# Two-layer hybrid network: gated feed-forward, three-branch attention, linear recurrence, mLSTM mixers

A Trainium2 kernel in raw Bass, and a series of changes to it. Each change is traced through the code, then its result is given.

Each of two layers runs a gated feed-forward block, a mixer (attention branches, a linear recurrence and an mLSTM) and a second feed-forward block on a residual held in SBUF. The sync queue streams weight chunks into two `raw` slots; the scalar and vector engines split them into high and low parts, and the tensor engine forms each weight product from three matmuls a tile into PSUM banks. In attention, four passes a layer over 16 units go from scores in `bank[u % 4]` through `T`, `PR` and `PT` to sums in `bank[6]` and `bank[7]`, which the vector engine scales and adds into `o_all`. Engines are ordered only by semaphores; a `Signal` computes a wait value as layer times increments per layer, plus an offset for initial increments, plus a count. Dependent vector instructions are ordered by `steps.done`, which waits on `dve_step`, or by a wait on another semaphore.

## The inputs

The reference program's inputs, by name, type and shape:

~~~text
x: float32 [1, 512, 1024]
ffn1_norm: float32 [2, 1024]
ffn1_w1: float32 [2, 1024, 2816]
ffn1_w3: float32 [2, 1024, 2816]
ffn1_w2: float32 [2, 2816, 1024]
mix_norm: float32 [2, 1024]
w_in: float32 [2, 1024, 2848]
nsa_cmp_pos_k: float32 [2, 32, 64]
nsa_cmp_w1_k: float32 [2, 2048, 256]
nsa_cmp_w2_k: float32 [2, 256, 64]
nsa_cmp_pos_v: float32 [2, 32, 64]
nsa_cmp_w1_v: float32 [2, 2048, 256]
nsa_cmp_w2_v: float32 [2, 256, 64]
lru_conv_w: float32 [2, 4, 256]
lru_conv_b: float32 [2, 256]
lru_w_a: float32 [2, 4, 64, 64]
lru_b_a: float32 [2, 4, 64]
lru_w_x: float32 [2, 4, 64, 64]
lru_b_x: float32 [2, 4, 64]
lru_lambda: float32 [2, 256]
ml_b_i: float32 [2, 4]
ml_b_f: float32 [2, 4]
head_norm: float32 [2, 16, 64]
w_out: float32 [2, 1024, 1024]
ffn2_norm: float32 [2, 1024]
ffn2_w1: float32 [2, 1024, 2816]
ffn2_w3: float32 [2, 1024, 2816]
ffn2_w2: float32 [2, 2816, 1024]
final_norm: float32 [1024]
~~~

## The kernel

This version passes the check below. Parts that the changes do not touch are left out, as marked.

~~~python
from contextlib import ExitStack
import concourse.bass as bass
from concourse import mybir
F32 = mybir.dt.float32
F32R = mybir.dt.float32r
ALU = mybir.AluOpType
ACT = mybir.ActivationFunctionType
AX_X = mybir.AxisListType.X
P = 128
LAYERS = 2
S = 512
ST = S // P
DT = 1024 // P
FT = 2816 // P
FH = FT // 2
HD = 64
EPS = 1e-6
HEADS = 8
HPG = 4
NCMP = (S - 32) // 16 + 1
CP = 16
MASKED = 1e33
WIN_TILES = 16
U_Q, U_KC, U_VC, U_KS, U_XR, U_GR, U_QM, U_KM = 0, 4, 5, 6, 8, 10, 12, 14
TM_A, TM_B = 288, 512
UP_W, DOWN_W, TM_W = DT * P, FH * P, TM_A + TM_B
N_UP1, N_DN1, N_WIN, N_TM, N_OUT, N_UP2, N_DN2, N_CHUNKS = 0, 44, 60, 76, 84, 92, 136, 152
class Signal:
    def __init__(self, sem, before, per_layer):
        self.sem, self.before, self.per_layer = sem, before, per_layer
    def at(self, layer, count):
        return layer * self.per_layer + self.before + count
class Steps:
    def __init__(self, eng, sem):
        self.eng, self.sem, self.base, self.n = eng, sem, 0, 0
    def mark(self, ins):
        ins.then_inc(self.sem, 1)
        self.n += 1
        return self.base + self.n
    def done(self, ins):
        return self.eng.wait_ge(self.sem, self.mark(ins))
def build(nc, d, out):
    ctx = ExitStack()
    with ctx:
        enter = ctx.enter_context
        def sb(name, shape, dt=F32):
            return enter(nc.sbuf_tensor(name, shape, dt))
# ... lines 48 to 75 left out
        def region(size):
            at = (top[0] + 63) // 64 * 64
            top[0] = at + size
            return at
        def at(name, offset, shape, dt=F32):
            return nc.alloc_sbuf_tensor_at(name, shape, dt, offset=offset)
# ... lines 82 to 95 left out
        U = at("U", mix, [P, WIN_TILES, S])
# ... lines 97 to 101 left out
        T = at("T", r1, [P, 2, S])
        PR = at("PR", r1 + 4096, [P, 2, S])
        PT = at("PT", r1 + 8192, [P, 2, S])
# ... lines 105 to 119 left out
        def sm(name, shape, state=[0]):
            n = 4
            for k in shape[1:]:
                n *= k
            t = at(name, small + state[0], shape)
            state[0] += (n + 31) // 32 * 32
            assert state[0] <= SMALL_BYTES
            return t
# ... lines 128 to 132 left out
        cmp_max = sm("cmp_max", [P, 32])
        cmp_sum = sm("cmp_sum", [P, 32])
        n_max = sm("n_max", [P, 16])
        sums = sm("sums", [P, 4, 16])
# ... lines 137 to 146 left out
        bank = [enter(nc.psum_tensor(f"bank{i}", [P, 512], F32)) for i in range(8)]
        def signal(name, per_layer, before=0):
            return Signal(enter(nc.semaphore(name)), before, per_layer)
        consts_loaded = signal("consts_loaded", 0)
        x_loaded = signal("x_loaded", 0)
        pool_consts = signal("pool_consts", 0)
        pool_zero = signal("pool_zero", 0)
        dve_consts = signal("dve_consts", 0)
        w_loaded = [signal(f"w_loaded{s}", 16 * N_CHUNKS // 2) for s in range(2)]
        w_hi_done = signal("w_hi_done", N_CHUNKS)
        w_lo_done = signal("w_lo_done", N_CHUNKS, 2)
        chunk_done = signal("chunk_done", N_CHUNKS, 2)
        resid_ready = signal("resid_ready", 24, 2)
        x_hi_done = signal("x_hi_done", 24, 8)
        x_lo_done = signal("x_lo_done", 24, 8)
        sq_ready = signal("sq_ready", 24, 8)
        sq_added = signal("sq_added", 24, 8 + 2)
        norm_sum = signal("norm_sum", 3)
        mean_ready = signal("mean_ready", 3)
        root_ready = signal("root_ready", 3)
        rstd_ready = signal("rstd_ready", 3)
        g_scaled_done = signal("g_scaled_done", 2 * FT)
        silu_done = signal("silu_done", 2 * FT)
        u_scaled_done = signal("u_scaled_done", 2 * FT)
        hidden_ready = signal("hidden_ready", 2 * FT)
        hidden_hi = signal("hidden_hi", 2 * FT)
        hidden_lo = signal("hidden_lo", 2 * FT)
        u_done = signal("u_done", WIN_TILES)
        rcol_ready = signal("rcol_ready", 1)
        rcol_done = signal("rcol_done", 1)
        tm_taken = signal("tm_taken", 1)
        cmp_w_loaded = [signal(f"cmp_w_loaded{i}", 16) for i in range(2)]
        layer_w_ready = signal("layer_w_ready", 1)
        k_all_ready = signal("k_all_ready", 4)
        zc_ready = [signal(f"zc_ready{i}", 1) for i in range(2)]
        cmp_h_ready = signal("cmp_h_ready", 1)
# ... lines 183 to 208 left out
        lru_ms_done = signal("lru_ms_done", 1)
        lru_root = signal("lru_root", 1)
        lru_normed = signal("lru_normed", 1)
        lru_hi_done = signal("lru_hi_done", 2)
        lru_lo_done = signal("lru_lo_done", 2)
        q_loaded = [signal(f"q_loaded{i}", 64) for i in range(4)]
        att_s_ready = signal("att_s_ready", 64, 16)
        att_scored = signal("att_scored", 64, 4)
        att_exp_done = signal("att_exp_done", 64, 2)
        att_tr_ready = signal("att_tr_ready", 64, 2)
        att_copied = signal("att_copied", 64, 2)
        att_pv_ready = signal("att_pv_ready", 64, 2)
        acc_taken = signal("acc_taken", 4)
        if_t_ready = signal("if_t_ready", 1)
        ml_abs = signal("ml_abs", 1)
        ml_exp = signal("ml_exp", 1)
        ml_arg = signal("ml_arg", 1)
        ml_ln = signal("ml_ln", 1)
        ml_rows = signal("ml_rows", 1)
        ml_cols_ready = signal("ml_cols_ready", 1)
        ml_cols_done = signal("ml_cols_done", 1)
        ml_em = signal("ml_em", 1)
        ml_m_ready = signal("ml_m_ready", 4)
        ml_d_done = signal("ml_d_done", 16, 0)
        ml_e_done = signal("ml_e_done", 16, 0)
        ml_s_ready = signal("ml_s_ready", 16)
        ml_w_done = signal("ml_w_done", 16, 2)
        ml_pv = signal("ml_pv", 16, 2)
        ml_o_done = signal("ml_o_done", 1)
        o_sq_done = signal("o_sq_done", 1)
        o_ms_done = signal("o_ms_done", 1)
        o_root = signal("o_root", 1)
        o_normed = signal("o_normed", 1)
        h_t_ready = signal("h_t_ready", 6)
        h_hi_done = signal("h_hi_done", 6)
        h_lo_done = signal("h_lo_done", 6, 0)
        dve_step = signal("dve_step", 0)
        waits_met = signal("waits_met", 0)
        out_ready = signal("out_ready", 0)
        out_stored = signal("out_stored", 0)
        def wait_alone(eng, sem, value):
            eng.wait_ge(sem, value).then_inc(waits_met.sem, 1)
        block = enter(nc.Block())
        @block.sync
        def _(sp):
            sp.dma_start(resid[:], d["x"]).then_inc(x_loaded.sem, 16)
            def stream(l, n, slot, src):
                sp.wait_ge(w_lo_done.sem, l * N_CHUNKS + n + 1)
                sp.dma_start(raw[slot][:, 0:src.shape[1]], src).then_inc(w_loaded[slot].sem, 16)
            with sp.Fori(0, LAYERS) as l:
                def ffn(up, down, n_up, n_down):
                    with sp.Fori(0, FT) as m:
                        for s in range(2):
                            stream(l, n_up + 2 * m + s, s, up[l, m, s])
                    with sp.Fori(0, DT) as m:
                        for s in range(2):
                            stream(l, n_down + 2 * m + s, s, down[l, m, s])
                ffn(d["up1"], d["down1"], N_UP1, N_DN1)
                with sp.Fori(0, WIN_TILES // 2) as j:
                    for s in range(2):
                        stream(l, N_WIN + 2 * j + s, s, d["w_in"][l, 2 * j + s])
                sp.wait_ge(chunk_done.sem, chunk_done.at(l, N_WIN))
                for i in range(2):
                    sp.dma_start(cmp_w1[i][:], d["cmp_w1"][l, i]).then_inc(cmp_w_loaded[i].sem, 16)
                with sp.Fori(0, DT // 2) as j:
                    for s in range(2):
                        stream(l, N_TM + 2 * j + s, s, d["w_tm"][l, 2 * j + s])
                for s in range(2):
                    stream(l, N_OUT + s, s, d["w_out"][l, s])
                sp.wait_ge(cmp_h_ready.sem, cmp_h_ready.at(l, 1))
                wait_alone(sp, u_done.sem, u_done.at(l, WIN_TILES))
                with sp.Fori(0, 2) as b:
                    with sp.Fori(0, 2) as g:
                        for h in range(HPG):
                            sp.wait_ge(att_s_ready.sem, l * 64 + (b * 2 + g) * 16 + 4 * h + 4)
                            sp.dma_start(q_head[h][:], U[HD * (h % 2):HD * (h % 2) + HD, g * 2 + (U_Q + h // 2), :])\
                              .then_inc(q_loaded[h].sem, 16)
                with sp.Fori(1, DT // 2) as j:
                    for s in range(2):
                        stream(l, N_OUT + 2 * j + s, s, d["w_out"][l, 2 * j + s])
                ffn(d["up2"], d["down2"], N_UP2, N_DN2)
            for m in range(DT):
                sp.wait_ge(out_ready.sem, m + 1)
                sp.dma_start(out[:, m, :], resid[:, m, :]).then_inc(out_stored.sem, 16)
            sp.wait_ge(out_stored.sem, 16 * DT)
        @block.gpsimd
        def _(pool):
            loads = [(gains, "gains"), (head_gain, "head_gain"), (lru_par, "lru_par"), (gate_w, "gate_w"),
                     (cmp_pos, "cmp_pos"), (cmp_w2, "cmp_w2"), (ml_bias, "ml_bias")]
            for t, name in loads:
                pool.dma_start(t[:], d[name]).then_inc(consts_loaded.sem, 16)
            zero = 0
            for t, v in [(ones, 1.0), (ident, 0.0), (halves, 0.0), (causal, 1.0), (cmp_mask, 1.0),
                         (pick, 1.0), (gate_bd, 0.0), (kcT, 0.0), (vc_bd, 0.0)]:
                nc.gpsimd.memset(t[:], v).then_inc(pool_zero.sem, 1)
                zero += 1
            nc.gpsimd.iota(dist[:], pattern=[[-1, S]], base=S - P, channel_multiplier=1,
                           allow_small_or_imprecise_dtypes=True).then_inc(pool_zero.sem, 1)
            nc.gpsimd.iota(cmp_bias[:], pattern=[[0, 2], [P, ST], [0, 4], [-16, 32]], base=-31, channel_multiplier=1,
                           allow_small_or_imprecise_dtypes=True).then_inc(pool_zero.sem, 1)
            for h in range(HEADS):
                nc.gpsimd.memset(neg_slope[:, h:h + 1], -(2.0 ** -(h + 1))).then_inc(pool_zero.sem, 1)
            zero += 2 + HEADS
            pool.wait_ge(pool_zero.sem, zero)
            sel = nc.gpsimd.affine_select
            sel(out=ident[:], in_=ident[:], compare_op=ALU.not_equal, fill=1.0, base=0, pattern=[[-1, P]],
                channel_multiplier=1).then_inc(pool_consts.sem, 1)
            sel(out=causal[:], in_=causal[:], compare_op=ALU.is_ge, fill=0.0, base=0, pattern=[[1, P]],
                channel_multiplier=-1).then_inc(pool_consts.sem, 1)
            sel(out=dist[:], in_=dist[:], compare_op=ALU.is_ge, fill=MASKED, base=S - P, pattern=[[-1, S]],
                channel_multiplier=1).then_inc(pool_consts.sem, 1)
            sel(out=cmp_bias[:], in_=cmp_bias[:], compare_op=ALU.is_ge, fill=MASKED, base=-31,
                pattern=[[0, 2], [P, ST], [0, 4], [-16, 32]], channel_multiplier=1).then_inc(pool_consts.sem, 1)
            sel(out=cmp_mask[:], in_=cmp_mask[:], compare_op=ALU.is_ge, fill=0.0, base=-31,
                pattern=[[P, ST], [-16, 32]], channel_multiplier=1).then_inc(pool_consts.sem, 1)
            sel(out=pick[:], in_=pick[:], compare_op=ALU.is_equal, fill=0.0, base=0, pattern=[[-1, 4], [0, P]],
                channel_multiplier=1).then_inc(pool_consts.sem, 1)
        POOL_CONSTS = 6
        @block.tensor
        def _(pe):
            mm = nc.tensor.matmul
            pe.sem_inc(chunk_done.sem, 2)
            pe.sem_inc(att_s_ready.sem, 16)
            pe.sem_inc(att_tr_ready.sem, 2)
            pe.sem_inc(att_pv_ready.sem, 2)
            pe.sem_inc(ml_pv.sem, 2)
            pe.wait_ge(pool_consts.sem, POOL_CONSTS)
            pe.wait_ge(dve_consts.sem, 1)
            def product(slot, tiles, a_hi, a_lo, k0, dst, first, last, tile_wait=None):
                for k in range(tiles):
                    if tile_wait is not None:
                        tile_wait(k)
                    wh = w_hi[slot][:, k * P:(k + 1) * P]
                    wl = w_lo[slot][:, k * P:(k + 1) * P]
                    mm(dst, wh, a_hi[:, k0 + k, :], start=first and k == 0, stop=False)
                    mm(dst, wh, a_lo[:, k0 + k, :], start=False, stop=False)
                    ins = mm(dst, wl, a_hi[:, k0 + k, :], start=False, stop=last and k == tiles - 1)
                return ins
            with pe.Fori(0, LAYERS) as l:
                def chunk_split(n):
                    pe.wait_ge(w_lo_done.sem, w_lo_done.at(l, n + 1))
                def norm(q):
                    pe.wait_ge(sq_added.sem, sq_added.at(l, 8 * q))
                    mm(bank[6][:, :], ones[:], sumsq[:], start=True, stop=True).then_inc(norm_sum.sem, 1)
                def up(f, n_up, m, first):
                    n = n_up + 2 * m
                    chunk_split(n)
                    pe.wait_ge(g_scaled_done.sem, g_scaled_done.at(l, f * FT + m))
                    wait = (lambda k: pe.wait_ge(x_lo_done.sem, x_lo_done.at(l, (16 * f - 8) + k + 1))) if first else None
                    product(0, DT, x_hi, x_lo, 0, bank[0][:], True, True, wait).then_inc(chunk_done.sem, 1)
                    if first:
                        norm(2 * f)
                    chunk_split(n + 1)
                    pe.wait_ge(u_scaled_done.sem, u_scaled_done.at(l, f * FT + m))
                    product(1, DT, x_hi, x_lo, 0, bank[1][:], True, True).then_inc(chunk_done.sem, 1)
                def down(f, n_down, j):
                    for i in range(2):
                        m = 2 * j + i
                        n = n_down + 2 * m
                        pe.wait_ge(resid_ready.sem, resid_ready.at(l, 16 * f + m - 1))
                        for s in range(2):
                            chunk_split(n + s)
                            pe.wait_ge(hidden_lo.sem, hidden_lo.at(l, f * FT + FH * (s + 1)))
                            product(s, FH, hid_hi, hid_lo, FH * s, bank[4 + i][:], s == 0, s == 1)\
                                .then_inc(chunk_done.sem, 1)
                for f, n_up, n_down in ((0, N_UP1, N_DN1),):
                    up(f, n_up, 0, True)
                    with pe.Fori(1, FT) as m:
                        up(f, n_up, m, False)
                    with pe.Fori(0, DT // 2) as j:
                        down(f, n_down, j)
                def w_in(j, first):
                    for i in range(2):
                        chunk_split(N_WIN + 2 * j + i)
                        if not first:
                            pe.wait_ge(u_done.sem, u_done.at(l, 2 * j + i - 1))
                        wait = (lambda k: pe.wait_ge(x_lo_done.sem, x_lo_done.at(l, k + 1))) if first and i == 0 else None
                        product(i, DT, x_hi, x_lo, 0, bank[2 + i][:], True, True, wait).then_inc(chunk_done.sem, 1)
                        if first and i == 0:
                            norm(1)
# ... lines 389 to 408 left out
                for kv in range(2):
                    pe.wait_ge(cmp_w_loaded[kv].sem, cmp_w_loaded[kv].at(l, 16))
                    pe.wait_ge(zc_ready[kv].sem, zc_ready[kv].at(l, 1))
                    for m in range(2):
                        o = (2 * kv + m) * 64
# ... lines 414 to 465 left out
                for c in range(2):
                    ins = mm(bank[c][:], halves[:], lru[1][:, c, :], start=True, stop=True)
                ins.then_inc(lru_ms_ready.sem, 1)
                wait_alone(pe, ml_rows.sem, ml_rows.at(l, 1))
# ... lines 470 to 500 left out
                with pe.Fori(0, 2) as b:
                    with pe.Fori(0, 2) as g:
                        kv = b * 2 + g
                        def scores(u):
                            h, i = u // ST, u % ST
                            if i == 0:
                                pe.wait_ge(q_loaded[h].sem, l * 64 + kv * 16 + 16)
                            wait_alone(pe, att_scored.sem, l * 64 + kv * 16 + u + 1)
                            w = (i + 1) * P
                            ins = mm(bank[u % 4][:, 0:w], q_head[h][:, i * P:(i + 1) * P], k_all[:, kv, 0:w],
                                     start=True, stop=True)
                            ins.then_inc(att_s_ready.sem, 1)
                        def flip(u):
                            pe.wait_ge(att_exp_done.sem, l * 64 + kv * 16 + u + 3)
                            pe.wait_ge(att_copied.sem, l * 64 + kv * 16 + u + 1)
                            for j in range(u % ST + 1):
                                ins = nc.tensor.transpose(bank[4 + u % 2][:, j * P:(j + 1) * P],
                                                          PR[:, u % 2, j * P:(j + 1) * P], ident[:])
                            ins.then_inc(att_tr_ready.sem, 1)
                        def values(u):
                            pe.wait_ge(att_copied.sem, l * 64 + kv * 16 + u + 3)
                            i = u % ST
                            if u == 0:
                                pe.wait_ge(acc_taken.sem, l * 4 + kv)
                            for j in range(i + 1):
                                ins = mm(bank[6 + u // 8][:, (u % 8) * HD:(u % 8 + 1) * HD],
                                         PT[:, u % 2, j * P:(j + 1) * P], v_all[:, kv, j, :],
                                         start=j == 0, stop=j == i)
                            ins.then_inc(att_pv_ready.sem, 1)
                        for u in range(3):
                            scores(u)
                        for u in range(16):
                            if u + 3 < 16:
                                scores(u + 3)
                            flip(u)
                            if u:
# ... lines 537 to 548 left out
                def w_out(j):
                    for i in range(2):
                        chunk_split(N_OUT + 2 * j + i)
                        pe.wait_ge(resid_ready.sem, resid_ready.at(l, DT + 2 * j + i - 1))
                        product(i, DT, h_hi, h_lo, 0, bank[4 + i][:], True, True).then_inc(chunk_done.sem, 1)
                with pe.Fori(0, DT // 2) as j:
                    w_out(j)
                up(1, N_UP2, 0, True)
                with pe.Fori(1, FT) as m:
                    up(1, N_UP2, m, False)
                with pe.Fori(0, DT // 2) as j:
# ... lines 560 to 563 left out
        def _(act):
            fn = nc.scalar.activation
            act.sem_inc(att_exp_done.sem, 2)
            act.sem_inc(att_copied.sem, 2)
            act.wait_ge(consts_loaded.sem, 16 * CONST_LOADS)
            act.wait_ge(x_loaded.sem, 16)
            def split_hi(l, n, half, slot, width):
                act.wait_ge(w_loaded[slot].sem, w_loaded[slot].at(l, 16 * half + 16))
                act.wait_ge(chunk_done.sem, chunk_done.at(l, n - 1))
                fn(w_hi[slot][:, 0:width], raw[slot][:, 0:width], ACT.Copy).then_inc(w_hi_done.sem, 1)
            def next_hi(l, n, half, s, width):
                split_hi(l, n + 2 + s, half + 1, s, width)
            def norm_input(l, r, m, q):
                g = gains[:, q, bass.ds(m, 1)]
                tile = resid[:, bass.ds(m, 1), :].rearrange("p a s -> p (a s)")
                fn(x_hi[:, bass.ds(m, 1), :].rearrange("p a s -> p (a s)"), tile, ACT.Copy, scale=g)\
                    .then_inc(x_hi_done.sem, 1)
            def square(l, r, m, slot):
                wait_alone(act, sq_added.sem, sq_added.at(l, r + m - 1))
                fn(sq[:, slot, :], resid[:, bass.ds(m, 1), :].rearrange("p a s -> p (a s)"), ACT.Square)\
                    .then_inc(sq_ready.sem, 1)
            def root(l, q):
                act.wait_ge(mean_ready.sem, mean_ready.at(l, q + 1))
                fn(mean_sq[:], mean_sq[:], ACT.Sqrt).then_inc(root_ready.sem, 1)
# ... lines 588 to 590 left out
            with act.Fori(0, LAYERS) as l:
                def up(f, n_up, m, width, first=False):
                    n, half = n_up + 2 * m, n_up // 2 + m
                    next_hi(l, n, half, 0, width)
                    if first:
                        root(l, 2 * f)
                    act.wait_ge(g_scaled_done.sem, g_scaled_done.at(l, f * FT + m + 1))
                    fn(g_silu[:], g_scaled[:], ACT.Silu).then_inc(silu_done.sem, 1)
                    next_hi(l, n, half, 1, width)
                    act.wait_ge(hidden_ready.sem, hidden_ready.at(l, f * FT + m + 1))
                    fn(hid_hi[:, bass.ds(m, 1), :].rearrange("p a s -> p (a s)"), hidden[:], ACT.Copy)\
                        .then_inc(hidden_hi.sem, 1)
# ... lines 603 to 614 left out
                def ffn(f, n_up, n_down, r, q, next_width):
                    up(f, n_up, 0, UP_W, True)
                    nc.scalar.preload_act_table(ACT.Silu)
                    with act.Fori(1, FT - 1) as m:
                        up(f, n_up, m, UP_W)
                    up(f, n_up, FT - 1, DOWN_W)
                    with act.Fori(0, DT // 2 - 1) as j:
                        project(n_down, r, q, j, 2, (DOWN_W, DOWN_W))
                    project(n_down, r, q, DT // 2 - 1, 2, (DOWN_W, next_width))
# ... lines 624 to 705 left out
                with act.Fori(0, 2) as b:
                    with act.Fori(0, 2) as g:
                        pas = l * 64 + (b * 2 + g) * 16
                        def exps(u):
                            act.wait_ge(att_scored.sem, pas + u + 5)
                            act.wait_ge(att_tr_ready.sem, pas + u + 1)
                            w = (u % ST + 1) * P
                            fn(PR[:, u % 2, 0:w], T[:, u % 2, 0:w], ACT.Exp, bias=n_max[:, u:u + 1],
                               accum_out=sums[:, b * 2 + g, u:u + 1]).then_inc(att_exp_done.sem, 1)
                        exps(0)
                        for u in range(16):
# ... lines 717 to 721 left out
                            fn(PT[:, u % 2, 0:w], bank[4 + u % 2][:, 0:w], ACT.Copy).then_inc(att_copied.sem, 1)
                act.wait_ge(acc_taken.sem, acc_taken.at(l, 4))
                fn(o_sq[:], o_all[:].rearrange("p t h d -> p (t h) d"), ACT.Square).then_inc(o_sq_done.sem, 1)
                act.wait_ge(o_ms_done.sem, o_ms_done.at(l, 1))
# ... lines 726 to 735 left out
                    project(N_OUT, DT, 3 * l + 2, j, 1, (UP_W, UP_W))
                ffn(1, N_UP2, N_DN2, 2 * DT, 3 * l + 3, 0)
            root(LAYERS, 0)
        @block.vector
        def _(dve):
            tt, ts, stt = nc.vector.tensor_tensor, nc.vector.tensor_scalar, nc.vector.scalar_tensor_tensor
            steps = Steps(dve, dve_step.sem)
            dve.sem_inc(w_lo_done.sem, 2)
            dve.sem_inc(sq_added.sem, 2)
            dve.sem_inc(resid_ready.sem, 2)
            dve.sem_inc(att_scored.sem, 4)
            dve.sem_inc(ml_w_done.sem, 2)
            dve.wait_ge(consts_loaded.sem, 16 * CONST_LOADS)
            dve.wait_ge(pool_consts.sem, POOL_CONSTS)
            dve.wait_ge(x_loaded.sem, 16)
            nc.vector.memset(halves[0:HD, 0:HD], 1.0)
            nc.vector.memset(halves[HD:P, HD:P], 1.0).then_inc(dve_consts.sem, 1)
            for h in range(HEADS):
                ts(cmp_bias[:, h % 2, :, h // 2, :], cmp_bias[:, h % 2, :, h // 2, :], neg_slope[:, h:h + 1], None, ALU.mult)
            def flat(t, m):
                return t[:, bass.ds(m, 1), :].rearrange("p a s -> p (a s)")
            def split_lo(l, n, slot, width):
                dve.wait_ge(w_hi_done.sem, w_hi_done.at(l, n + 1))
                tt(w_lo[slot][:, 0:width], raw[slot][:, 0:width], w_hi[slot][:, 0:width].bitcast(F32), ALU.subtract)\
                    .then_inc(w_lo_done.sem, 1)
            def norm_low(l, r, m, q):
                dve.wait_ge(x_hi_done.sem, x_hi_done.at(l, r + m + 1))
                stt(flat(x_lo, m), flat(resid, m), gains[:, q, bass.ds(m, 1)], flat(x_hi, m).bitcast(F32),
                    ALU.mult, ALU.subtract).then_inc(x_lo_done.sem, 1)
            def norm_add(l, r, m, slot):
                dve.wait_ge(sq_ready.sem, sq_ready.at(l, r + m + 1))
                dve.wait_ge(sq_added.sem, sq_added.at(l, r + m))
                tt(sumsq[:], sumsq[:], sq[:, slot, :], ALU.add).then_inc(sq_added.sem, 1)
            def norm_finish(l, q):
                dve.wait_ge(norm_sum.sem, norm_sum.at(l, q + 1))
                ts(mean_sq[:], bank[6][:], 1.0 / (DT * P), EPS, ALU.mult, ALU.add).then_inc(mean_ready.sem, 1)
                dve.wait_ge(root_ready.sem, root_ready.at(l, q + 1))
                nc.vector.reciprocal(rstd[:], mean_sq[:]).then_inc(rstd_ready.sem, 1)
                dve.wait_ge(rstd_ready.sem, rstd_ready.at(l, q + 1))
# ... lines 775 to 779 left out
            with dve.Fori(0, LAYERS) as l:
                steps.base, steps.n = l * DVE_STEPS + before, 0
                def up(f, n_up, m, width, first=False):
                    n = n_up + 2 * m
# ... lines 784 to 786 left out
                    dve.wait_ge(chunk_done.sem, chunk_done.at(l, n + 1))
                    tt(g_scaled[:], bank[0][:], rstd[:], ALU.mult).then_inc(g_scaled_done.sem, 1)
                    if not first:
                        split_lo(l, n + 2, 0, width)
                    dve.wait_ge(chunk_done.sem, chunk_done.at(l, n + 2))
                    tt(u_scaled[:], bank[1][:], rstd[:], ALU.mult).then_inc(u_scaled_done.sem, 1)
                    split_lo(l, n + 3, 1, width)
                    dve.wait_ge(silu_done.sem, silu_done.at(l, f * FT + m + 1))
                    dve.wait_ge(u_scaled_done.sem, u_scaled_done.at(l, f * FT + m + 1))
                    tt(hidden[:], g_silu[:], u_scaled[:], ALU.mult).then_inc(hidden_ready.sem, 1)
                    dve.wait_ge(hidden_hi.sem, hidden_hi.at(l, f * FT + m + 1))
                    tt(flat(hid_lo, m), hidden[:], flat(hid_hi, m).bitcast(F32), ALU.subtract)\
                        .then_inc(hidden_lo.sem, 1)
# ... lines 800 to 814 left out
                def ffn(f, n_up, n_down, r, q, next_width):
                    up(f, n_up, 0, UP_W, True)
                    with dve.Fori(1, FT - 1) as m:
                        up(f, n_up, m, UP_W)
                    up(f, n_up, FT - 1, DOWN_W)
                    steps.done(nc.vector.memset(sumsq[:], 0.0)).then_inc(waits_met.sem, 1)
                    with dve.Fori(0, DT // 2 - 1) as j:
                        project(n_down, r, q, j, 2, 0.5, (DOWN_W, DOWN_W))
                    project(n_down, r, q, DT // 2 - 1, 2, 0.5, (DOWN_W, next_width))
# ... lines 824 to 826 left out
                def take_u(m, i, n):
                    dve.wait_ge(chunk_done.sem, chunk_done.at(l, n + 1))
                    tt(flat(U, m), bank[2 + i][:], rstd[:], ALU.mult).then_inc(u_done.sem, 1)
# ... lines 830 to 856 left out
                for c in range(2):
                    par = lru_par[:, l, c, :]
                    steps.done(ts(lru[0][:, c, :], U[:, U_XR + c, :], par[:, 3:4], par[:, 4:5], ALU.mult, ALU.add))
                    for tap in (2, 1, 0):
                        lag = 3 - tap
                        ins = stt(lru[0][:, c, lag:S], U[:, U_XR + c, 0:S - lag], par[:, tap:tap + 1],
                                  lru[0][:, c, lag:S], ALU.mult, ALU.add)
                        if tap:
                            steps.done(ins)
# ... lines 866 to 874 left out
                for half in range(2):
                    dve.wait_ge(cmp_s_ready.sem, cmp_s_ready.at(l, half + 1))
                    ins = stt(T[:, half, :], bank[2 + half][:], HD ** -0.5,
                              cmp_bias[:, half, :, :, :].rearrange("p t h n -> p (t h n)"),
                              ALU.mult, ALU.add)
                steps.done(ins)
                t4 = T[:].rearrange("p a (b n) -> p (a b) n", n=32)
                steps.done(nc.vector.tensor_reduce(cmp_max[:], t4, AX_X, ALU.max))
                tt(t4, t4, wide(cmp_max[:], 32), ALU.subtract).then_inc(cmp_t_done.sem, 1)
                dve.wait_ge(if_t_ready.sem, if_t_ready.at(l, 1))
                ts(rows[0][:], bank[6][0:4, :], ml_bias[:, l, 0:1], None, ALU.add)
                steps.done(ts(rows[1][:], bank[7][0:4, :], ml_bias[:, l, 1:2], None, ALU.add))
                stt(rows[2][:], rows[1][:], -1.0, rows[1][:], ALU.mult, ALU.max).then_inc(ml_abs.sem, 1)
                dve.wait_ge(sp_exp.sem, sp_exp.at(l, 1))
                ts(spt[:, 2, :], spt[:, 1, :], 1.0, None, ALU.add).then_inc(sp_arg.sem, 1)
                dve.wait_ge(ml_exp.sem, ml_exp.at(l, 1))
                ts(rows[3][:], rows[2][:], 1.0, None, ALU.add).then_inc(ml_arg.sem, 1)
                dve.wait_ge(cmp_p_done.sem, cmp_p_done.at(l, 1))
                p4 = PR[:].rearrange("p a (b n) -> p (a b) n", n=32)
                steps.done(nc.vector.tensor_reduce(cmp_sum[:], p4, AX_X, ALU.add))
                for par in range(2):
                    pt4 = PR[:, par, :].rearrange("p (t h n) -> p t h n", t=ST, n=32)
                    ins = tt(pt4, pt4, cmp_mask[:].unsqueeze(2).to_broadcast([P, ST, 4, 32]), ALU.mult)
                ins.then_inc(cmp_pm_done.sem, 1)
                def log1p(e, u, ln, a, b, arg_sem, arg_count, ln_sem, ln_count):
                    dve.wait_ge(arg_sem, arg_count)
                    steps.done(ts(a, u, -1.0, None, ALU.add))
                    steps.done(tt(a, e, a, ALU.subtract))
                    steps.done(nc.vector.reciprocal(b, u))
                    steps.done(tt(a, a, b, ALU.mult))
                    dve.wait_ge(ln_sem, ln_count)
                    steps.done(tt(ln, ln, a, ALU.add))
                log1p(spt[:, 1, :], spt[:, 2, :], spt[:, 3, :], spt[:, 4, :], spt[:, 5, :],
                      sp_arg.sem, sp_arg.at(l, 2), sp_ln.sem, sp_ln.at(l, 1))
                steps.done(ts(spt[:, 4, :], lru_par[:, l, :, 7], -1.0, 0.0, ALU.mult, ALU.max))
                steps.done(tt(spt[:, 4, :], spt[:, 4, :], spt[:, 3, :], ALU.add))
                ts(sp4[:], spt[:, 4, :], 4.0, None, ALU.mult).then_inc(sp_done.sem, 1)
                log1p(rows[2][:], rows[3][:], rows[4][:], rows[5][:], rows[2][:],
# ... lines 913 to 915 left out
                steps.done(nc.vector.memset(rows[5][:], 1.0))
                steps.done(nc.vector.tensor_tensor_scan(rows[2][:], rows[5][:], rows[1][:], 0.0, ALU.mult, ALU.add))
                steps.done(tt(rows[3][:], rows[0][:], rows[2][:], ALU.subtract))
                steps.done(nc.vector.tensor_tensor_scan(rows[4][:], rows[3][:], rows[3][:], 0.0, ALU.max, ALU.max))
                steps.done(tt(rows[5][:], rows[2][:], rows[4][:], ALU.add))
                ts(rows[4][:], rows[4][:], -1.0, None, ALU.mult).then_inc(ml_rows.sem, 1)
                steps.done(nc.vector.reciprocal(cmp_sum[:], cmp_sum[:]))
                c3 = cmp_sum[:].rearrange("p (a t h) -> p a t h", a=2, t=ST)
                g4 = gates[:].rearrange("p t (h a c) -> p a t h c", a=2, c=3)
                dve.wait_ge(tm_taken.sem, tm_taken.at(l, 1))
# ... lines 926 to 933 left out
                tt(lru[2][:], lru[2][:], lru[0][:], ALU.mult)
                steps.done(ts(lru[3][:], lru[1][:], 1.0, None, ALU.add))
                steps.done(nc.vector.reciprocal(lru[3][:], lru[3][:]))
                ts(lru[4][:], lru[1][:], -1.0, 1.0, ALU.mult, ALU.add).then_inc(lru_om.sem, 1)
                dve.wait_ge(lru_om.sem, lru_om.at(l, 1))
                steps.done(tt(lru[4][:], lru[4][:], lru[3][:], ALU.mult))
# ... lines 940 to 944 left out
                for c in range(2):
                    ins = nc.vector.tensor_tensor_scan(lru[3][:, c, :], lru[4][:, c, :], lru[1][:, c, :], 0.0,
                                                       ALU.mult, ALU.add)
                steps.done(ins)
                dve.wait_ge(lru_gelu.sem, lru_gelu.at(l, 1))
# ... lines 950 to 964 left out
                def exponent(n):
                    h, j = n // ST, n % ST
                    if j == 0:
                        dve.wait_ge(ml_m_ready.sem, ml_m_ready.at(l, h + 1))
                    ts(ml_e[:, n % 2, 0:S - j * P], bank[6][:, j * P:S], bcol[:, j, h:h + 1], 0.0, ALU.add, ALU.min)\
                        .then_inc(ml_d_done.sem, 1)
# ... lines 971 to 997 left out
                PASS_STEPS = 16 + 4
                with dve.Fori(0, 2) as b:
                    with dve.Fori(0, 2) as g:
                        kv = b * 2 + g
                        pas = l * 64 + kv * 16
                        steps.base, steps.n = l * DVE_STEPS + before + kv * PASS_STEPS, done_before
                        for u in range(16):
                            h, i = u // ST, u % ST
# ... lines 1006 to 1008 left out
                            steps.done(stt(T[:, u % 2, 0:w], dist[:, S - w:S], neg_slope[:, bass.ds(g * HPG + h, 1)],
                                           bank[u % 4][:, 0:w], ALU.mult, ALU.add))
                            nc.vector.tensor_reduce(n_max[:, u:u + 1], T[:, u % 2, 0:w], AX_X, ALU.max, negate=True)\
                                .then_inc(att_scored.sem, 1)
                        dve.wait_ge(att_exp_done.sem, pas + 18)
                        steps.done(nc.vector.reciprocal(rec[:], sums[:, kv, :]))
                        gv = gates[:].rearrange("p t (h c) -> p c h t", c=3)
                        gv = gv[:, bass.ds(b + 1, 1), bass.ds(g * HPG, HPG), :].rearrange("p a h t -> p (a h) t")
                        steps.done(tt(coef[:].rearrange("p (h t) -> p h t", h=HPG), rec[:].rearrange("p (h t) -> p h t", h=HPG),
                                      gv, ALU.mult))
                        dve.wait_ge(att_pv_ready.sem, pas + 18)
                        for n in range(2):
                            ins = tt(att_o[:, n, :].rearrange("p (u d) -> p u d", u=8),
                                     bank[6 + n][:].rearrange("p (u d) -> p u d", u=8), wide(coef[:, 8 * n:8 * n + 8], HD),
                                     ALU.mult)
                        steps.done(ins)
                        for n in range(2):
                            o = o_all[:].rearrange("p t h d -> p h t d")[:, bass.ds(g * HPG + 2 * n, 2), :, :]
                            ins = tt(o, o, att_o[:, n, :].rearrange("p (h t d) -> p h t d", h=2, t=ST), ALU.add)
                            if n == 0:
                                steps.done(ins)
                        ins.then_inc(acc_taken.sem, 1)
                        dve.wait_ge(acc_taken.sem, l * 4 + kv + 1)
                        assert steps.n == done_before + PASS_STEPS
                steps.base, steps.n = l * DVE_STEPS + before, done_before + 4 * PASS_STEPS
                dve.wait_ge(o_sq_done.sem, o_sq_done.at(l, 1))
                steps.done(nc.vector.tensor_reduce(h_ss[:], o_sq[:], AX_X, ALU.add))
                ts(h_ms[:], h_ss[:], 1.0 / HD, EPS, ALU.mult, ALU.add).then_inc(o_ms_done.sem, 1)
                dve.wait_ge(o_root.sem, o_root.at(l, 1))
                steps.done(nc.vector.reciprocal(h_rs[:], h_ms[:]))
                o3 = o_all[:].rearrange("p t h d -> p (t h) d")
                tt(o3, o3, wide(h_rs[:], HD), ALU.mult).then_inc(o_normed.sem, 1)
                for c in range(2):
                    dve.wait_ge(lru_hi_done.sem, lru_hi_done.at(l, c + 1))
                    tt(h_lo[:, 4 + c, :], lru[2][:, c, :], h_hi[:, 4 + c, :].bitcast(F32), ALU.subtract)\
# ... lines 1044 to 1047 left out
                    stt(h_lo[:, k, :], bank[n % 4][:], head_gain[:, l, k:k + 1], h_hi[:, k, :].bitcast(F32),
                        ALU.mult, ALU.subtract).then_inc(h_lo_done.sem, 1)
                steps.done(nc.vector.memset(sumsq[:], 0.0)).then_inc(waits_met.sem, 1)
                with dve.Fori(0, DT // 2) as j:
                    project(N_OUT, DT, 3 * l + 2, j, 1, 1.0, (UP_W, UP_W))
                ffn(1, N_UP2, N_DN2, 2 * DT, 3 * l + 3, 0)
                assert steps.n == DVE_STEPS, steps.n
            norm_finish(LAYERS, 0)
            for m in range(DT):
                stt(resid[:, m, :], resid[:, m, :], gains[:, 3 * LAYERS, m:m + 1], rstd[:], ALU.mult, ALU.mult)\
                    .then_inc(out_ready.sem, 1)
MIX_BYTES, SMALL_BYTES = 98368, 5120
DVE_STEPS = 144
CONST_LOADS = 7
def wide(ap, n):
    return ap.unsqueeze(len(ap.shape)).to_broadcast([*ap.shape, n])
def block_halves(src, par):
    v = src.rearrange("p (n c two) -> p two c n", two=2, c=8)[:, par, :, :]
    return (slice(0, 8), v[:, :, 0:NCMP]), (slice(8, 16), v[:, :, 1:NCMP + 1])
def kernel(**inputs):
    import numpy as np
    import concourse.bacc as bacc
    from concourse.bass_utils import run_bass_kernel_spmd
    a = {k: np.asarray(v) for k, v in inputs.items()}
    L = LAYERS
    def tiles(w, kt, mt):
        return w.reshape(L, kt, P, mt, P).transpose(0, 3, 2, 1, 4).reshape(L, mt, P, kt * P)
    def down(w):
        w = w.reshape(L, 2, FH, P, DT, P).transpose(0, 4, 1, 3, 2, 5)
        return w.reshape(L, DT, 2, P, FH * P)
    def up(w1, w3):
        return np.stack([tiles(w1, DT, FT), tiles(w3, DT, FT)], axis=2)
    w = a["w_in"]
    fm = np.concatenate([w[:, :, 0:768], w[:, :, 768:896], w[:, :, 1024:1152], w[:, :, 1304:2328]], axis=2)
    tm = np.concatenate([w[:, :, 896:1024], w[:, :, 1152:1280], w[:, :, 1280:1304], w[:, :, 2584:2592],
                         w[:, :, 2328:2584], w[:, :, 2592:2848]], axis=2)
    def cols(v, n):
        return v.reshape(*v.shape[:-1], n, P)
# ... lines 1086 to 1109 left out
    d = {k: nc.dram_tensor(f"{k}_dram", v.shape, F32, kind="ExternalInput").ap() for k, v in arrays.items()}
    out = nc.dram_tensor("out_dram", (P, DT, S), F32, kind="ExternalOutput").ap()
# ... lines 1112 to 1115 left out
~~~

## The check

Each version is built for the chip and then run in the instruction-level simulator with its race detector on. The run must end, and the outputs must be finite and agree with the reference within bounds. A version can fail by a data race (a PSUM bank conflict among them), a semaphore race, a deadlock, NaN or inf, wrong values, a read of memory that it has not written, or a refusal by the build. The simulator fills memory that was never written with NaN and refuses most reads of bytes that still belong to an earlier tile.

## Change 1, to the kernel above

~~~diff
--- before.py
+++ after.py
@@ -165,9 +165,9 @@
         mean_ready = signal("mean_ready", 3)
         root_ready = signal("root_ready", 3)
         rstd_ready = signal("rstd_ready", 3)
-        g_scaled_done = signal("g_scaled_done", 2 * FT)
+        g_scaled_done = signal("g_scaled_done", 2 * FT, 1)
         silu_done = signal("silu_done", 2 * FT)
-        u_scaled_done = signal("u_scaled_done", 2 * FT)
+        u_scaled_done = signal("u_scaled_done", 2 * FT, 1)
         hidden_ready = signal("hidden_ready", 2 * FT)
         hidden_hi = signal("hidden_hi", 2 * FT)
         hidden_lo = signal("hidden_lo", 2 * FT)
@@ -218,7 +218,7 @@
         att_tr_ready = signal("att_tr_ready", 64, 2)
         att_copied = signal("att_copied", 64, 2)
         att_pv_ready = signal("att_pv_ready", 64, 2)
-        acc_taken = signal("acc_taken", 4)
+        acc_taken = signal("acc_taken", 4, 1)
         if_t_ready = signal("if_t_ready", 1)
         ml_abs = signal("ml_abs", 1)
         ml_exp = signal("ml_exp", 1)
@@ -521,7 +521,7 @@
                             pe.wait_ge(att_copied.sem, l * 64 + kv * 16 + u + 3)
                             i = u % ST
                             if u == 0:
-                                pe.wait_ge(acc_taken.sem, l * 4 + kv)
+                                pe.wait_ge(acc_taken.sem, l * 4 + kv + 1)
                             for j in range(i + 1):
                                 ins = mm(bank[6 + u // 8][:, (u % 8) * HD:(u % 8 + 1) * HD],
                                          PT[:, u % 2, j * P:(j + 1) * P], v_all[:, kv, j, :],
@@ -745,6 +745,9 @@
             dve.sem_inc(resid_ready.sem, 2)
             dve.sem_inc(att_scored.sem, 4)
             dve.sem_inc(ml_w_done.sem, 2)
+            dve.sem_inc(g_scaled_done.sem, 1)
+            dve.sem_inc(u_scaled_done.sem, 1)
+            dve.sem_inc(acc_taken.sem, 1)
             dve.wait_ge(consts_loaded.sem, 16 * CONST_LOADS)
             dve.wait_ge(pool_consts.sem, POOL_CONSTS)
             dve.wait_ge(x_loaded.sem, 16)
@@ -1028,7 +1031,7 @@
                             if n == 0:
                                 steps.done(ins)
                         ins.then_inc(acc_taken.sem, 1)
-                        dve.wait_ge(acc_taken.sem, l * 4 + kv + 1)
+                        dve.wait_ge(acc_taken.sem, l * 4 + kv + 2)
                         assert steps.n == done_before + PASS_STEPS
                 steps.base, steps.n = l * DVE_STEPS + before, done_before + 4 * PASS_STEPS
                 dve.wait_ge(o_sq_done.sem, o_sq_done.at(l, 1))
~~~

The change makes the vector engine add one to `g_scaled_done`, `u_scaled_done` and `acc_taken` at the start, and raises their offsets and the literal `acc_taken` waits by one. Two things are to be checked: whether every wait on `acc_taken`, literal or through `at`, counts the initial increment exactly once, and whether every wait on `g_scaled_done` and `u_scaled_done` stands for the same vector instruction as before.

The vector engine adds one to `acc_taken` at the start, and `ins.then_inc(acc_taken.sem, 1)` adds one per pass, so after pass `kv` of layer `l` the count is 4l + kv + 2. The vector engine waits for `l * 4 + kv + 2`, that number. The first `values` of a pass waits for `l * 4 + kv + 1`, the count left by the pass before. The scalar engine's `acc_taken.at(l, 4)` is 4l + 1 + 4, the count after pass 3. Each holds the initial increment once.

The printed waits on `g_scaled_done` and `u_scaled_done` all go through `at`, which now adds one. With 44 writes a layer and `FT` = 22, tile m of block f brings each count to 44l + 22f + m + 2. `at(l, f * FT + m + 1)`, before Silu and before the product into `hidden`, is that number. `at(l, f * FT + m)` on the tensor engine is the previous tile's count. For the first tile it is 1, which `dve.sem_inc` supplies ahead of the vector engine's first wait. Every wait ends on the same vector instruction.

Verdict: it passes the check.

Result: the version passed the check.

## Change 2, on top of change 1

~~~diff
--- before.py
+++ after.py
@@ -521,7 +521,7 @@
                             pe.wait_ge(att_copied.sem, l * 64 + kv * 16 + u + 3)
                             i = u % ST
                             if u == 0:
-                                pe.wait_ge(acc_taken.sem, l * 4 + kv + 1)
+                                pe.wait_ge(acc_taken.sem, l * 4 + kv)
                             for j in range(i + 1):
                                 ins = mm(bank[6 + u // 8][:, (u % 8) * HD:(u % 8 + 1) * HD],
                                          PT[:, u % 2, j * P:(j + 1) * P], v_all[:, kv, j, :],
~~~

The change lowers the tensor engine's `acc_taken` wait in `values` from `l * 4 + kv + 1` to `l * 4 + kv`. Two things are to be checked: whether the first `values` of a pass writes `bank[6]` only after the vector engine has read the previous pass's sums, and whether the vector engine's own `acc_taken` wait precedes the scoring on which the next pass's `att_copied` depends.

With the initial increment, `acc_taken` stands at 4l + kv + 1 when pass `kv` may begin, and the tensor engine now asks for 4l + kv, which is met one pass early. The first `values` has a second wait, `att_copied` at `l * 64 + kv * 16 + u + 3`. With u = 0 and two initial increments, that is this pass's first copy into `PT`. The scalar engine issues that copy after `exps(0)`, where it waits for `att_scored` at `pas + 5`. Four increments are initial, so the fifth beyond `pas` is the vector engine's reduce for unit 0 of this same pass.

The vector engine reaches that reduce after ending the previous pass with `dve.wait_ge(acc_taken.sem, l * 4 + kv + 2)`. That count is raised by the second add into `o_all`, behind both reads of `bank[6]` and `bank[7]` on a queue that the Trainium skill ("PSUM — Partial Sum Buffer") calls strict FIFO.

So the sums are read before the vector engine scores unit 0, that scoring precedes the copy, and the copy precedes the matmul that overwrites `bank[6]`. The scalar engine's `acc_taken.at(l, 4)` is still 4l + 5, the fourth pass.

Verdict: it passes the check.

Result: the version passed the check.

## Change 3, on top of change 2

~~~diff
--- before.py
+++ after.py
@@ -218,7 +218,7 @@
         att_tr_ready = signal("att_tr_ready", 64, 2)
         att_copied = signal("att_copied", 64, 2)
         att_pv_ready = signal("att_pv_ready", 64, 2)
-        acc_taken = signal("acc_taken", 4, 1)
+        acc_taken = signal("acc_taken", 4)
         if_t_ready = signal("if_t_ready", 1)
         ml_abs = signal("ml_abs", 1)
         ml_exp = signal("ml_exp", 1)
~~~

The change sets the offset in the declaration of `acc_taken` to zero, while the initial increment stays and the wait in `values` reads `l * 4 + kv`. Two things are to be checked: whether the scalar engine's `acc_taken.at(l, 4)` is reached only after the fourth pass's add into `o_all`, and whether `values` overwrites `bank[6]` and `bank[7]` only after the previous pass has been read.

`acc_taken` starts at 1 and gains one per pass, so it reads 4l + 4 after pass 2 and 4l + 5 after pass 3. With offset zero, `acc_taken.at(l, 4)` is 4l + 4. The Square comes after the scalar engine's last copy into `PT`, and its wait needs only pass 2. That copy needs `flip(15)`; `values` runs one unit behind `flip`, so `values(14)` of pass 3 stands behind `flip(15)` on the tensor engine, and `values(15)` waits for that last copy, `att_copied` at 64l + 66. Both read `PT`; the vector engine's reads of the sums and its adds into `o_all` follow. No wait puts the Square's write of `o_sq`, which may share bytes with `PT` (its line is left out), after those `PT` reads, or its read of `o_all` after pass 3's adds.

The wait in `values`, `l * 4 + kv`, is also met one pass early. The matmul further waits for this pass's first copy into `PT`, which the scalar engine issues after waiting in `exps(0)` for the first reduce of this pass. The vector engine issues that reduce after its own wait for the previous pass's add, which stands behind its reads of `bank[6]` and `bank[7]`. That place holds.

The Square does not: it runs against an unfinished fourth pass, and `o_all` alone makes it a data race.

Verdict: it fails with a data race.

Result: the version failed with a data race.

~~~text
RaceCondition: Single-core race (core 0)
WRITE(o_sq_84) without proper synchronization with prior op READ(PT_76) which is PE instruction #2754, but this WRITE is only synchronized with PE instructions through #2753.
Prior Instruction I-1866 :  PE Matmult wait:S[att_copied]>=R[PE_tmp_1847] out=[dt.float32@bank7_set+384:[[512, 128], [1, 64]]] in=[dt.float32@v_all_86_set:R[PE_tmp_1686][[1024, 128], [1, 64]], dt.float32@PT_76_set:[[1024, 128], [1, 128]]] start_tensor_calc=True stop_tensor_calc=False tile_size=(128, 128) tile_position=(0, 0) 
Current Instruction I-3197 : ACT Activation wait:S[acc_taken]>=R[Activation_tmp_3194] out=[dt.float32@o_sq_84_set:[[3072, 128], [1, 3072]]] in=[dt.float32@o_all_89_set:[[3072, 128], [1, 3072]], 0, 1, 0] func=ActivationFunctionType.Square  update:S[o_sq_done]++1
~~~

## Change 4, to the kernel above

~~~diff
--- before.py
+++ after.py
@@ -243,6 +243,7 @@
         h_hi_done = signal("h_hi_done", 6)
         h_lo_done = signal("h_lo_done", 6, 0)
         dve_step = signal("dve_step", 0)
+        act_step = signal("act_step", 0)
         waits_met = signal("waits_met", 0)
         out_ready = signal("out_ready", 0)
         out_stored = signal("out_stored", 0)
@@ -891,7 +892,7 @@
                 ts(rows[3][:], rows[2][:], 1.0, None, ALU.add).then_inc(ml_arg.sem, 1)
                 dve.wait_ge(cmp_p_done.sem, cmp_p_done.at(l, 1))
                 p4 = PR[:].rearrange("p a (b n) -> p (a b) n", n=32)
-                steps.done(nc.vector.tensor_reduce(cmp_sum[:], p4, AX_X, ALU.add))
+                nc.vector.tensor_reduce(cmp_sum[:], p4, AX_X, ALU.add)
                 for par in range(2):
                     pt4 = PR[:, par, :].rearrange("p (t h n) -> p t h n", t=ST, n=32)
                     ins = tt(pt4, pt4, cmp_mask[:].unsqueeze(2).to_broadcast([P, ST, 4, 32]), ALU.mult)
@@ -1057,7 +1058,7 @@
                 stt(resid[:, m, :], resid[:, m, :], gains[:, 3 * LAYERS, m:m + 1], rstd[:], ALU.mult, ALU.mult)\
                     .then_inc(out_ready.sem, 1)
 MIX_BYTES, SMALL_BYTES = 98368, 5120
-DVE_STEPS = 144
+DVE_STEPS, ACT_STEPS = 143, 1
 CONST_LOADS = 7
 def wide(ap, n):
     return ap.unsqueeze(len(ap.shape)).to_broadcast([*ap.shape, n])
~~~

The change removes the step wait after the `tensor_reduce` into `cmp_sum`, lowers `DVE_STEPS` to 143, and adds a semaphore `act_step` and a constant `ACT_STEPS`. Two things are to be checked: whether the reduce is ordered before the multiply that overwrites `PR` and the reciprocal that reads `cmp_sum`, and whether every `dve_step` wait matches the increments made in each layer.

`tensor_reduce(cmp_sum[:], p4, AX_X, ALU.add)` reads all 1024 columns of `PR`. The next vector instruction is the `par` = 0 multiply, which writes `PR[:, 0, :]` in place, 512 of those columns. The reduce now carries no increment, and no wait stands between the two. The Trainium skill ("VectorE: DVE Perf Modes") calls the drain between vector instructions a start-to-start gap and not a data-visibility fence. It reports stale data for the opposite order, read after write; for this write after read it grants no completion either. The check's race detector therefore finds a write to `PR` with an earlier read of `PR` still open: the first multiply is a data race.

The other consumer is covered. Before `reciprocal(cmp_sum[:], cmp_sum[:])` stand several `steps.done` waits, such as the one on the memset of `rows[5]`, on instructions queued behind the reduce.

The counts agree. `mark` increments and `done` waits on the same running number, a layer makes one mark fewer, 144 - 1 = 143, and `DVE_STEPS` sets layer 1's base to match. No printed line uses `act_step` or `ACT_STEPS`.

Verdict: it fails with a data race.

Result: the version failed with a data race.

~~~text
RaceCondition: Single-core race (core 0)
WRITE(PR_75) without proper synchronization with prior op READ(PR_75) which is DVE instruction #283, but this WRITE is only synchronized with DVE instructions through #280.
Prior Instruction I-4222 : DVE TensorReduce wait:S[cmp_p_done]>=R[DVE_tmp_4182] out=[dt.float32@cmp_sum_98_set:[[32, 128], [1, 32]]] in=[dt.float32@PR_75_set:[[1024, 128], [32, 32], [1, 32]]] op=AluOpType.add axis=AxisListType.X 
Current Instruction I-4223 : DVE TensorTensor out=[dt.float32@PR_75_set:[[1024, 128], [1, 512]]] in=[dt.float32@PR_75_set:[[1024, 128], [1, 512]], dt.float32@cmp_mask_set:[[128, 128], [32, 4], [0, 4], [1, 32]]] op=AluOpType.mult 
~~~
